# A change to a kernel

A Trainium2 kernel in raw Bass. Each change is traced through the code before it is run; then its result is given, and at the end why.

## The inputs

From the reference program:

~~~python
D_MODEL = 1024
BATCH = 1
SEQ = 256
DEPTH = 2
HEAD_DIM = 64
N_FOX = 6
N_DSA = 5
N_SB = 5
N_IDX_HEADS = 8
IDX_DIM = 64
TOPK_MAX = 256
N_MEM = 256
N_CA_HEADS = 4
CA_HEAD_DIM = 128
D_FF = 2816
ROPE_THETA = 10000.0
Q_BLOCK = 128
NORM_EPS = 1e-6
N_BRANCH = 3
HALF_STEP = 0.5
FGATE_BIAS_OFFSET = 3.0
FOX_W = N_FOX * HEAD_DIM
DSA_W = N_DSA * HEAD_DIM
SB_W = N_SB * HEAD_DIM
CA_W = N_CA_HEADS * CA_HEAD_DIM
IN_SPLITS = (3 * FOX_W, N_FOX, 3 * DSA_W, N_IDX_HEADS * IDX_DIM, IDX_DIM, N_IDX_HEADS, 3 * SB_W, N_BRANCH * D_MODEL)
D_IN = 3 * FOX_W + N_FOX + 3 * DSA_W + N_IDX_HEADS * IDX_DIM + IDX_DIM + N_IDX_HEADS + 3 * SB_W + N_BRANCH * D_MODEL
MIX_WIDTH = D_MODEL
SSD_HEADS = 8
SSD_HEAD_DIM = 64
SSD_INNER = SSD_HEADS * SSD_HEAD_DIM
SSD_GROUPS = 2
SSD_STATE = 128
SSD_CONV = 4
SSD_CHUNK = 256
SSD_XBC = SSD_INNER + 2 * SSD_GROUPS * SSD_STATE
SC_HEADS = 4
SC_HEAD_DIM = 64
SC_WIDTH = SC_HEADS * SC_HEAD_DIM
SC_CONV = 3
NSA_HEADS = 4
NSA_HEAD_DIM = 64
def setup_inputs(seed=0):
    out = dict(first_inputs(seed))
    for name, value in second_inputs(seed + 1).items():
        if name != "x":
            out[name + "_2"] = value
    return out
def setup_inputs(seed=0):
    import zlib
    import numpy as np
    out = dict(_drawn_inputs(seed))
    spreads = {}
    factors = {'ca_norm': 6.855,
     'mem_norm': 6.093,
     'ssd_d_2': 5.052,
     'ssd_norm_w_2': 3.205,
     'cmp_k_pos_2': 64.0,
     'cmp_v_pos_2': 28.475,
     'ffn_norm_w_2': 3.147,
     'ffn_conv_b_2': 3.199,
     'final_norm_w_2': 8.691,
     'ffn2_norm': 3.374}
    for name, (base, spread) in spreads.items():
        noise = np.random.default_rng([zlib.crc32(name.encode()), seed]).standard_normal(out[name].shape)
        drawn = base * np.exp(spread * noise) if base else spread * noise
        out[name] = jnp.asarray(drawn.astype(out[name].dtype))
    for name, factor in factors.items():
        out[name] = (out[name] * factor).astype(out[name].dtype)
    return out
~~~

## The kernel

This version passes the check below. Parts that the changes do not touch are left out, as marked.

~~~python
import numpy as np
import concourse.bass as bass
from concourse import mybir
import itertools
from contextlib import ExitStack
F32 = mybir.dt.float32
I32 = mybir.dt.int32
ALU = mybir.AluOpType
ACT = mybir.ActivationFunctionType
AX = mybir.AxisListType
P = 128
D = 1024
S = 256
T = S // P
C = D // P
# ... lines 16 to 95 left out
    def value(self, name):
        return self.n.get(name, 0)
class Banks:
    def __init__(self, n, where):
        self.n, self.where, self.queue = n, where, [(b, None) for b in range(4)]
# ... lines 101 to 105 left out
    def first(self, these):
        self.count(len(self.queue))
        self.queue.sort(key=lambda entry: these.index(entry[0]) if entry[0] in these else len(these))
# ... lines 109 to 112 left out
        b, _ = self.queue.pop(0)
# ... lines 114 to 124 left out
        self.queue = [(b, r) for b, r in self.queue if b < 4]
        return sorted(last.items())
    def set_free(self, queue):
        self.count(len(self.queue))
        self.queue = queue
    def all_free(self):
        self.count(len(self.queue))
        self.queue = [(b, None) for b, _ in self.queue]
    def released(self, name="dve_released"):
        return self.n.value(name) + sum(r == name for _, r in self.queue)
def build(nc, io, out, plan, found):
    const_at, _ = constants()
    n_const = sum(w for _, w in const_at.values())
    ctx = ExitStack()
    with ctx:
# ... lines 140 to 144 left out
        xg = sb("xg", [P, C, S])
        hT = sb("hT", [P, C, S])
        memN = sb("memN", [P, C, S])
        rbc = sb("rbc", [P, S])
# ... lines 149 to 152 left out
        arena = sb("arena", [P, 11100])
# ... lines 154 to 162 left out
        a4 = sb("a4", [P, 4, S])
        b4 = sb("b4", [P, 4, S])
# ... lines 165 to 167 left out
        bank = [ctx.enter_context(nc.psum_tensor(f"bank{i}", [P, 512], F32)) for i in range(8)]
# ... lines 169 to 174 left out
        class Carve:
            def __init__(self, t, at=0):
                self.t, self.at = t, at
            def __call__(self, *dims):
                w = int(np.prod(dims))
                v = self.t[:, self.at:self.at + w]
                self.at += w
                assert self.at <= self.t.shape[1]
                if len(dims) == 2:
                    return v.rearrange("p (a b) -> p a b", b=dims[1])
                if len(dims) == 3:
                    return v.rearrange("p (a b c) -> p a b c", b=dims[1], c=dims[2])
                return v
# ... lines 188 to 202 left out
        ca = Carve(arena)
# ... lines 204 to 212 left out
        ca = Carve(arena)
        cqT, ckT, cv, coT = ca(CA_H, S), ca(CA_H, S), ca(T, CA_W), ca(CA_H, S)
        value_parts = [ca(3, P) for _ in range(2)]
        ca = Carve(arena)
# ... lines 217 to 231 left out
        ca = Carve(arena)
        sums = [ca(4, 512) for _ in range(3)]
        out_rows = ca(T, D)
        ups, up_parts = ca(4, S), ca(2, S)
        ca = Carve(arena, 3 * 4 * 512)
        mem_rows, mem_sq = ca(T, D), ca(T, D)
        ang = mem_sq.rearrange("p t (f s) -> p t f s", s=S)[:, :, 0:2, :]
        trn = mem_sq.rearrange("p t (f s) -> p t f s", s=S)[:, :, 2:4, :]
        posf = ca(S)
        gate_places = {name: v_.rearrange("p (k two) s -> p k (two s)", two=2)
                       for name, v_ in (("xg", xg[:, :, :]), ("gates", gates[:, 16:24, :]), ("scores", ixs))}
        exp_warm = sb("exp_warm", [P, 1])
        gate_aside = [a4[:, :, :].rearrange("p a b -> p (a b)")[:, 3 * P * k:3 * P * (k + 1)] for k in range(2)]
# ... lines 245 to 250 stand in the diff
        head_places = [cg(4, 512) for _ in range(2)]
        head_kept = [e4[:, 0:2, :], a4[:, 2:4, :]]
        head_aside = e4[:, 2:4, :].rearrange("p a b -> p (a b)")
        cw = Carve(work, T * CA_H * S)
        memory_t = [cw(4, P) for _ in range(4)]
        cg = Carve(g3)
        mem_sums = [cg(4, 512) for _ in range(3)]
        Th = work[:, 22 * S:22 * S + 2048].rearrange("p (i c s) -> p i c s", i=4, s=P)
        snaps = [t_[:, :, :].rearrange("p a b -> p (a b)").rearrange("p (i s) -> p i s", s=P) for t_ in (dmask, topw)]
        cs_ = Carve(small)
        ms, rstd, nhalf = cs_(2), cs_(2), cs_(2)
# ... lines 262 to 273 left out
        sem = {name: ctx.enter_context(nc.semaphore(name)) for name in (
            [f"weights_in{r}" for r in range(RING)]
            + ["ident_in", "x_in0", "x_in1", "consts_in",
# ... lines 277 to 290 left out
               "xg_ready",
# ... lines 292 to 297 left out
               "gate_tapped", "up_raw", "up_tapped", "conv_done", "silu_done", "up_convolved", "up_summed",
               "sums_made", "pair_read", "pair_staged", "product_done", "snapped", "t_ready", "tg_ready", "turn_done", "turn_kept",
               "halves_turned", "turned_used", "keys_turned", "keys_doubled", "kv_doubled",
# ... lines 301 to 307 stand in the diff
               "gate_ready",
               "mem_squared", "mem_rstd_done", "mem_scaled", "mem_ready", "memg_ready", "memt_ready", "weighed",
# ... lines 310 to 316 left out
        where = {}
# ... lines 318 to 357 left out
        SETS = ((4, 3, 2), (5, 6, 7))
        FIRST_SET = (0, 3, 2)
        def ffn_banks(f, early):
            return [bank[k][:, 0:P] for k in (FIRST_SET if f == early == 0 else SETS[f % 2])]
# ... lines 362 to 370 stand in the diff
            return gains[:, 16 * i + 8 * l + c:16 * i + 8 * l + c + 1]
        def gain2(l, at, c=0):
# ... lines 373 to 383 left out
        def tok_parts(cols):
            parts, a = [], 0
            for o, w, _ in cols:
                parts.append((a, o, w))
# ... lines 388 to 394 left out
            return w[:, 0:js, 0, 0, :], w[:, 0:js, 1, 0, :], w[:, 0:js, 0, 1, :], w[:, 0:js, 1, 1, :]
        def sums_of(i, n_, js, place=sums):
# ... lines 397 to 403 stand in the diff
        class Loader:
            def __init__(self, sp, n):
                self.sp, self.n, self.g, self.used = sp, n, 0, [None] * RING
            def slot(self, used_by):
                last = self.used.pop(0)
                self.used.append(used_by)
# ... lines 410 to 419 left out
            def down(self, w, l, rows, order=None):
                slots = -(-rows // (2 * P))
                tail = slots - tail_of(slots)
                for k in range(slots):
                    r = self.slot(("down_used", 1) if k < tail else ("acc_done", 4 if k == tail else 0))
                    v = ring[r][:, :].rearrange("p (c n) -> p c n", n=D)
                    first = P * order[2 * k] if order else 2 * P * k
# ... lines 427 to 434 left out
            def first(self, w_gu, between):
                r = self.slot(("up_done", 2))
                v = ring[r][:, :].rearrange("p (c n) -> p c n", n=S)
                for half, done in enumerate(("first_in", f"weights_in{r}")):
                    for a, o in ((0, 0), (P, D_FF)):
                        self.sp.dma_start(v[:, 4 * half:4 * half + 4, a:a + P],
                                          w_gu[0, 512 * half:512 * half + 512, o:o + P]
                                          .rearrange("(c p) n -> p c n", p=P)).then_inc(sem[done], 16)
                    if half == 0:
                        between()
# ... lines 445 to 458 left out
            def down_s(self, w_down, l, passes, short=False):
                for half in range(2):
                    for js in passes:
# ... lines 462 to 465 left out
                        first = 2 * P * js[0]
# ... lines 467 to 578 left out
        def _(pe):
# ... lines 580 to 582 left out
            def free(kind, releaser="dve_released"):
                last = banks.oldest()
                if last:
                    pe.wait_ge(sem[last[0]], last[1])
                return bank[banks.take(kind, releaser)]
# ... lines 588 to 594 left out
                        pe.wait_ge(sem["xg_ready"], n("xg_ready"))
# ... lines 596 to 711 left out
                    pe.wait_ge(sem["head_sums"], n("head_sums"))
# ... lines 713 to 717 left out
                            pe.wait_ge(sem["head_turned"], ahead)
                        if a is s2:
                            pe.wait_ge(sem["head_sums"], n("head_sums"))
                        for c in range(4):
                            mm = pe.matmul(out_, a[:, c, :], b_[:, c, :], start=(c == 0), stop=(c == 3))
                    mm.then_inc(sem["head_done"], 1)
                pe.wait_ge(sem["t_ready"], n("t_ready"))
# ... lines 725 to 734 left out
                    pe.wait_ge(sem["sums_made"], 2 * i + 2)
# ... lines 736 to 738 left out
                        pe.wait_ge(sem["dve_released"], first_read)
# ... lines 740 to 763 left out
                pe.wait_ge(sem["sums_made"], 2 * i + 2)
# ... lines 765 to 871 left out
                    pe.wait_ge(sem["xg_ready"], n("xg_ready"))
# ... lines 873 to 877 left out
                    pe.wait_ge(sem["xg_ready"], n("xg_ready"))
# ... lines 879 to 881 left out
                            mm.then_inc(sem["up_done"], 1)
                norm_step(1)
            sums_in = [sums]
            def ffn_s(between=None, early=EARLY_S, sums_free=False):
# ... lines 886 to 901 left out
                            .then_inc(sem["up_done"], 1)
# ... lines 903 to 905 left out
                    pe.wait_ge(sem["t_ready"], n("t_ready"))
                b11, b12, b21, b22 = src[:, 0:4, 0:P], src[:, 0:4, P:S], src[:, 4:8, 0:P], src[:, 4:8, P:S]
                t1, t2, t3, t4 = (Th[:, k, :, :] for k in range(4))
                for f in range(early, N_F):
                    slots.next(2)
                    a11, a12, a21, a22 = blocks_up(slots.r)
                    i = len(sum_slots)
                    s1, s2, s3, s4 = sums_of(i, P, 4, sums_in[0])
                    ra, rb, rc = ffn_banks(f, early)
                    def ahead(k):
                        if k in (1, 2):
                            pe.wait_ge(sem["sums_made"], 2 * i + k)
                        if f == 1 and k == 1:
                            norm_step(1.5 if two_norms[0] else 1)
                            factors_in[0] = 5
                    if f > early:
                        pe.wait_ge(sem["gu_ready"], gu0 + f - 1)
                    snap0 = n.value("snapped")
                    if f == early == 0:
                        pe.wait_ge(sem["sums_made"], 2 * i + 2)
# ... lines 926 to 942 left out
            def first_products(blocks, weight_sums, halves, token_sums, tiles, snap0):
                a11, a12, a22 = blocks
# ... lines 945 to 947 left out
                ra, rb, rc = tiles
# ... lines 949 to 958 left out
                if low_first:
                    pe.wait_ge(sem["xg_ready"], x0 + 1)
                    part(ra, a11, b11, lo, True, False)
                    pe.wait_ge(sem["xg_ready"], x0 + 2)
                    part(ra, a11, b11, hi, False, True)
                    pe.wait_ge(sem["xg_ready"], x0 + 3)
                    part(rc, s4, b22, lo, True, False)
                    part(rb, a12, b21, lo, True, False)
                    pe.wait_ge(sem["xg_ready"], x0 + 4)
                    part(rc, s4, b22, hi, False, True)
                else:
                    pe.wait_ge(sem["xg_ready"], x0 + 2)
# ... lines 971 to 973 left out
                    pe.wait_ge(sem["xg_ready"], x0 + 4)
# ... lines 975 to 978 left out
                pe.wait_ge(sem["t_ready"], t0 + 1)
                pe.wait_ge(sem["snapped"], snap0 + 1)
                part(ra, s2, t2, all_, False, True)
                pe.wait_ge(sem["snapped"], snap0 + 2)
                part(rc, s1, t1, all_, False, True)
                pe.wait_ge(sem["t_ready"], t0 + 2)
                pe.wait_ge(sem["snapped"], snap0 + 3)
# ... lines 986 to 988 left out
                pe.wait_ge(sem["t_ready"], t0 + 3)
                pe.wait_ge(sem["snapped"], snap0 + 4)
                part(ra, a22, t4, all_, False, True)
            def products(seven, snap0, bank_read=None):
                for i, (a, b_, out_, snap, start) in enumerate(seven):
                    if bank_read:
                        bank_read(i)
                    if snap:
                        pe.wait_ge(sem["snapped"], snap0 + snap)
                    for c in range(4):
                        mm = pe.matmul(out_, a[:, c, :], b_[:, c, :], start=(start and c == 0), stop=(c == 3),
                                       skip_group_check=True)
                    mm.then_inc(sem["product_done"], 1)
            def ffn2_s():
                gu0, gate0, snap0 = n.value("gu_ready"), n.value("gate_ready"), n.value("snapped")
                for p, f in enumerate(ORDER2[:EARLY2]):
                    if p == EARLY2 - 1:
                        slots.next(2)
                        first_slot = (slots.r, slots.loaded)
                    view, loaded = slots.next(2)
                    view = view.rearrange("p (c n) -> p c n", n=S)
                    pe.wait_ge(*loaded)
                    for half in range(2 if f < 21 else 1):
# ... lines 1012 to 1018 stand in the diff
                    else:
                        slots.next(2)
                    a11, a12, a21, a22 = blocks_up(slots.r)
# ... lines 1022 to 1038 stand in the diff
                    pe.wait_ge(sem["gate_ready"], gate0 + len(ORDER2) - tiles)
                    pe.wait_ge(sem["snapped"], snap0 + 5 * (last_ - tiles))
                down_s(PASS, lambda: read(1), lambda: read(0), lambda: pe.wait_ge(sem["gu_ready"], gu0 + len(ORDER2)),
                       short=True)
                banks.all_free()
                n("gate_ready", len(ORDER2))
                n("snapped", 5 * last_)
                n("gu_ready", len(ORDER2))
                chunk_order[0] = (4, 5, 0, 1, 6, 7, 2, 3)
            def down_s(passes, first_banks, second_banks=None, all_gu=None, short=False):
                tg0, pairs_ = n.value("tg_ready"), passes[-1][-1] + 1
                for half in range(2):
# ... lines 1051 to 1054 left out
                    for js in passes:
                        slots.next(4 if short and js == passes[-1] else 2)
                        a11, a12, a21, a22 = blocks_down(slots.r, len(js))
                        i = len(sum_slots)
                        s1, s2, s3, s4 = sums_of(i, S, len(js), sums_in[0])
                        pe.wait_ge(sem["sums_made"], 2 * i + 2)
# ... lines 1061 to 1063 left out
                        def product(name, where_, part, k):
                            j = js[k]
                            moving = dict(P1=guT[:, 2 * j, 0:P], P2=guT[:, 2 * j + 1, 0:P], P3=guT[:, 2 * j + 1, P:S],
                                          P4=Tg[:, j, 3, :], P5=Tg[:, j, 0, :], P6=Tg[:, j, 1, :], P7=Tg[:, j, 2, :])[name]
                            for m in range(2):
                                mm = pe.matmul(bank[4 * half + where_][:, S * part + P * m:S * part + P * (m + 1)],
                                               stat[name][:, k, P * m:P * (m + 1)], moving,
                                               start=(j == 0 and part == 0 and m == 0), stop=(j == pairs_ - 1),
                                               skip_group_check=True)
                            return mm
# ... lines 1074 to 1213 left out
                        pe.wait_ge(sem["dve_released"], outputs_kept)
# ... lines 1215 to 1232 left out
                    pe.wait_ge(sem["sums_made"], 2 * i + 2)
# ... lines 1234 to 1236 left out
                        pe.wait_ge(sem["dve_released"], branches_read)
# ... lines 1238 to 1246 left out
                            pe.wait_ge(sem["t_ready"], all_merged - 1 if snap == 1 else all_merged)
                        if snap:
                            pe.wait_ge(sem["snapped"], snap0 + snap)
# ... lines 1250 to 1272 left out
                    def ahead(k):
                        if q == 0 and k == 4:
                            norm_step(0)
                        if q == 0 and k == 5:
                            pe.wait_ge(sem["pair_read"], read0)
                        if q == 1 and k == 0:
                            norm_step(1)
                        if q == 2 and k == 0:
                            pe.wait_ge(sem["t_ready"], n("t_ready"))
                        if q == 2 and k == 5:
                            pe.wait_ge(sem["pair_read"], read0 + 2)
                    pe.wait_ge(sem["sums_made"], 2 * i + 2)
# ... lines 1285 to 1311 left out
                    pe.wait_ge(sem["sums_made"], 2 * i + 2)
# ... lines 1313 to 1336 left out
                down(coT, CA_H, lambda k: (sem["dve_released"], weighed + k + 1))
# ... lines 1338 to 1393 left out
                pe.wait_ge(sem["dve_released"], banks.released())
# ... lines 1395 to 1434 left out
                pe.wait_ge(sem["dve_released"], keys_kept)
# ... lines 1436 to 1551 left out
            pe.wait_ge(sem["xg_ready"], n.value("xg_ready"))
# ... lines 1553 to 1560 left out
            pe.wait_ge(sem["xg_ready"], n.value("xg_ready"))
# ... lines 1562 to 1565 left out
        def _(act):
# ... lines 1567 to 1574 left out
                        act.activation(xg[:, 7, :], xT[:, 7, :], ACT.Copy, scale=gained(7)).then_inc(sem["xg_ready"], 1)
# ... lines 1576 to 1588 left out
                        act.activation(snaps[q % 2][:, k, :], src_, ACT.Copy).then_inc(sem["snapped"], 1)
# ... lines 1590 to 1617 left out
                act.wait_ge(sem["head_done"], n("head_done"))
# ... lines 1619 to 1622 left out
                    act.wait_ge(sem["head_added"], k0 + k)
                act.activation(head_aside[:, 0:3 * P], y_[:, 0:3 * P], ACT.Copy).then_inc(sem["act_released"], 1)
                act.drain().then_inc(sem["head_copied"], 1)
# ... lines 1626 to 1685 left out
                           .then_inc(sem["snapped"], 1)
# ... lines 1687 to 1736 left out
            def ffn_s(between=None, early=EARLY_S):
                def silu(f):
                    act.wait_ge(sem["gate_ready"], n("gate_ready"))
                    act.activation(e4[:, f % 4, :], a4[:, f % 4, :], ACT.Silu).then_inc(sem["gate_sigmoid"], 1)
# ... lines 1741 to 1746 left out
                for f in range(early, N_F):
                    ra, _, rc = ffn_banks(f, early)
                    keep = snaps[f % 2]
                    p0 = n.value("product_done")
                    for k, (product, src) in enumerate(((1, ra), (2, rc), (3, ra), (5, ra))):
                        if f and k == (3 if early or f == 1 else 2):
                            silu(f - 1)
                        act.wait_ge(sem["product_done"], p0 + product)
                        act.activation(keep[:, k, :], src, ACT.Copy).then_inc(sem["snapped"], 1)
# ... lines 1756 to 1759 left out
            def ffn2_s(l):
# ... lines 1761 to 1764 left out
                def gate_tap(p):
                    act.wait_ge(sem["gate_ready"], n("gate_ready"))
                    first_tap(e4[:, p % 4, :], a4[:, p % 4, :], p, 0).then_inc(sem["gate_tapped"], 1)
                def up_part(p, tap):
# ... lines 1769 to 1772 left out
                    if tap == 1:
                        act.wait_ge(sem["up_convolved"], n.value("up_convolved"))
                        n("up_convolved")
                    act.activation(up_parts[:, tap, :], b4[:, p % 4, :], ACT.Copy, scale=vecs2[:, l, c:c + 1])                       .then_inc(sem["up_tapped"], 1)
                def silu(p):
                    w = min(P, D_FF2 - ORDER2[p] * P)
                    act.wait_ge(sem["conv_done"], n("conv_done"))
                    act.activation(a4[P - w:P, p % 4, :], e4[0:w, p % 4, :], ACT.Silu).then_inc(sem["silu_done"], 1)
                for p in range(EARLY2 - 1):
                    gate_tap(p)
                    act.wait_ge(sem["up_raw"], n("up_raw"))
                    for tap in (2, 1, 0):
                        up_part(p, tap)
# ... lines 1786 to 1792 stand in the diff
                    keep = snaps[p % 2]
                    p0 = n.value("product_done")
                    def snap(k, product, src):
                        if p < len(ORDER2):
                            act.wait_ge(sem["product_done"], p0 + product)
                            act.activation(keep[:, k, :], src, ACT.Copy).then_inc(sem["snapped"], 1)
# ... lines 1799 to 1807 stand in the diff
                    if q:
# ... lines 1809 to 1815 stand in the diff
                        act.drain()
                        n("product_done", 7)
# ... lines 1818 to 1932 left out
                        act.activation(snaps[q % 2][:, k, :], src_, ACT.Copy).then_inc(sem["snapped"], 1)
# ... lines 1934 to 1994 left out
        def _(pool):
            n = Counts()
            def power(dst, src, w, done="rstd_done"):
                pool.wait_ge(sem["ms_done"], n("ms_done"))
                pool.tensor_tensor(dst, src, nhalf[:, 0:1].to_broadcast([P, w]), ALU.pow).then_inc(sem[done], 1)
# ... lines 2000 to 2022 left out
            def memory_sums():
                t1, t2, t3, t4 = memory_t
                b11, b12, b21, b22 = memG[:, 0:4, 0:P], memG[:, 0:4, P:S], memG[:, 4:8, 0:P], memG[:, 4:8, P:S]
# ... lines 2026 to 2033 left out
            def gate_turned():
                pool.wait_ge(sem["pairs_kept"], n("pairs_kept"))
                b11, b12, b21, b22 = hT[:, 0:4, 0:P], hT[:, 0:4, P:S], hT[:, 4:8, 0:P], hT[:, 4:8, P:S]
# ... lines 2037 to 2043 left out
            def sums_at(place, r, loaded):
                pool.wait_ge(sem[loaded[0]], loaded[1])
                a11, a12, a21, a22 = blocks_up(r)
# ... lines 2047 to 2064 left out
                sums_at("xg", *fox_slots[l]).then_inc(sem["fox_sums"], 1)
# ... lines 2066 to 2077 left out
            def head_turned(l):
                b11, b12, b21, b22 = xg[:, 0:4, 0:P], xg[:, 0:4, P:S], xg[:, 4:8, 0:P], xg[:, 4:8, P:S]
                t1, t2, t3, t4 = head_t
                pool.wait_ge(sem["xg_ready"], gained_at[l])
                pool.tensor_tensor(t1, b12, b11, ALU.subtract)
                pool.tensor_tensor(t3, b22, b12, ALU.subtract)
                pool.drain().then_inc(sem["head_turned"], 1)
# ... lines 2085 to 2087 left out
                pool.tensor_tensor(t4, b21, t2, ALU.subtract).then_inc(sem["head_turned"], 1)
            def head_adds(k):
                pool.wait_ge(sem["head_copied"], n("head_copied"))
                added(head_kept[k], head_aside)
                pool.drain().then_inc(sem["head_added"], 1)
# ... lines 2093 to 2121 left out
            def gates_spread():
                for f in range(N_F):
                    g = e4[:, f % 4, :]
                    pool.wait_ge(sem["gate_sigmoid"], n("gate_sigmoid"))
                    pool.tensor_tensor(g, g, rbc[:, :], ALU.mult).then_inc(sem["gate_spread"], 1)
# ... lines 2127 to 2132 left out
            for l in range(DEPTH):
# ... lines 2134 to 2158 left out
                for _ in range(2):
                    power(rstd[:, :], ms[:, :], 2)
                gates_spread()
            power(rstd[:, :], ms[:, :], 2)
# ... lines 2163 to 2168 stand in the diff
                    pool.tensor_tensor(d[:, 1:S], d[:, 1:S], up_parts[:, 1, 0:S - 1], ALU.add)
                    pool.drain()
                    pool.wait_ge(sem["up_tapped"], n("up_tapped"))
                    pool.tensor_tensor(d[:, 2:S], d[:, 2:S], up_parts[:, 0, 0:S - 2], ALU.add)                        .then_inc(sem["up_convolved"], 1)
                pool.memset(guT[0:HD, N_F - 1, :], 0.0)
                for p in range(EARLY2 - 1):
                    taps(p)
                due = [(max(ORDER2.index(2 * j), ORDER2.index(2 * j + 1)), j) for j in range(N_J)]
                for p in range(EARLY2, len(ORDER2)):
# ... lines 2178 to 2185 stand in the diff
                        turned_sum(j)
                    pool.drain()
# ... lines 2188 to 2191 left out
                n("gu_ready", len(ORDER2))
                n("snapped", 5 * (len(ORDER2) - EARLY2))
            def pair_turned():
                pool.wait_ge(sem["h_ready"], n("h_ready", 2))
                b11, b12, b21, b22 = hT[:, 0:4, 0:P], hT[:, 0:4, P:S], hT[:, 4:8, 0:P], hT[:, 4:8, P:S]
# ... lines 2197 to 2203 left out
            def pair_sums(l, k):
# ... lines 2205 to 2214 left out
                a11, a12, a21, a22 = blocks_up(r)
# ... lines 2216 to 2234 left out
            for l in range(DEPTH):
                if l:
                    power(rstd[:, :], ms[:, :], 2)
# ... lines 2238 to 2242 left out
                pair_sums(l, 2)
                pair_sums(l, 3)
# ... lines 2245 to 2251 stand in the diff
        def _(v):
            n = Counts()
# ... lines 2254 to 2257 left out
            def tt(out_, a, b, op):
                return v.tensor_tensor(out_, a, b, op)
# ... lines 2260 to 2270 left out
            def turn_x(step, cs):
                b11, b12, b21, b22 = xg[:, 0:4, 0:P], xg[:, 0:4, P:S], xg[:, 4:8, 0:P], xg[:, 4:8, P:S]
# ... lines 2273 to 2285 left out
            def boundary(kind, gained, scale=1.0, turn=False):
                for k in range(4):
# ... lines 2288 to 2290 left out
                    if kind == "turned":
                        ts(xg[:, 2 * k, :], b[:, 0, :], gained(2 * k), None, ALU.mult)
                        ts(xg[:, 2 * k + 1, :], b[:, 1, :], gained(2 * k + 1), None, ALU.mult)\
                            .then_inc(sem["xg_ready"], 1)
# ... lines 2295 to 2304 left out
                        .then_inc(sem["xg_ready"], 1)
# ... lines 2306 to 2311 left out
                                ins.then_inc(sem["t_ready"], 1)
# ... lines 2313 to 2403 left out
            def make_sums(between=None):
                i = made[0]
                made[0] += 1
                loaded, _, (r, js, place) = sum_slots[i]
                if i >= 3:
                    v.wait_ge(sem[sum_slots[i - 3][1][0]], sum_slots[i - 3][1][1])
                v.wait_ge(sem[loaded[0]], loaded[1])
                a11, a12, a21, a22 = blocks_up(r) if js is None else blocks_down(r, js)
                s1, s2, s3, s4 = sums_of(i, P, 4, place) if js is None else sums_of(i, S, js, place)
                tt(s1, a21, a22, ALU.add)
                tt(s3, a11, a21, ALU.subtract).then_inc(sem["sums_made"], 1)
                if between:
                    between()
                v.drain()
# ... lines 2418 to 2426 stand in the diff
                tt(t1, b12, b11, ALU.subtract)
                tt(t3, b22, b12, ALU.subtract)
                v.drain()
                tt(t2, b22, t1, ALU.subtract)
                v.drain()
                tt(t4, b21, t2, ALU.subtract).then_inc(sem["t_ready"], 1)
            def last_gains():
                v.tensor_copy(gains[:, 16:96], bank[4][:, S + 16:S + 96])
            def ffn_s(between=None, early_=EARLY_S, sums_free=False):
                def early_read(f):
                    j = f % 4
                    v.wait_ge(sem["up_done"], n("up_done"))
                    tt(a4[:, j, :], seen("dve", "up_done")[:, 0:S], rbc[:, :], ALU.mult)\
                        .then_inc(sem["dve_released"], 1)
                    v.drain().then_inc(sem["gate_ready"], 1)
                    v.wait_ge(sem["up_done"], n("up_done"))
                    tt(b4[:, j, :], seen("dve", "up_done")[:, 0:S], rbc[:, :], ALU.mult)\
                        .then_inc(sem["dve_released"], 1)
                def early(f):
# ... lines 2446 to 2448 left out
                    tt(guT[:, f, :], e4[:, j, :], b4[:, j, :], ALU.mult).then_inc(sem["gu_ready"], 1)
# ... lines 2450 to 2464 left out
                for f in range(early_, N_F):
                    j = f % 4
                    ra, rb, rc = ffn_banks(f, early_)
                    keep = snaps[f % 2]
                    p0, k0 = n.value("product_done"), n.value("snapped")
                    v.wait_ge(sem["snapped"], k0 + 3)
# ... lines 2471 to 2480 left out
                    ins.then_inc(sem["gate_ready"], 1)
                    def up_part():
                        v.wait_ge(sem["snapped"], k0 + 4)
# ... lines 2484 to 2506 left out
            def boundary_s(kind, gained, scale, rope=False, last_products=None, turn=False):
# ... lines 2508 to 2517 left out
                def half(p):
                    def product(where_, part):
                        return bank[4 * p + where_][:, S * part:S * (part + 1)].rearrange("p (m s) -> p m s", s=P)
# ... lines 2521 to 2550 left out
                            .then_inc(sem["xg_ready"], 1)
# ... lines 2552 to 2573 left out
                if turn:
                    v.drain()
                    v.wait_ge(sem["xg_ready"], n.value("xg_ready"))
                    for step in (1, 2, 3, 4):
                        ins = turn_x(step, slice(2, 4))
                        if ins:
                            ins.then_inc(sem["t_ready"], 1)
# ... lines 2581 to 2586 left out
                tt(hT[:, 0, :], hT[:, 0, :], hT[:, 1, :], ALU.add).then_inc(sem["sums_ready"], 1)
            def col(l, c):
                return vecs2[:, l, c:c + 1]
            def ffn2_s(l):
                def raw(p):
                    v.wait_ge(sem["up_done"], n("up_done"))
                    tt(a4[:, p % 4, :], seen("dve", "up_done")[:, 0:S], rbc[:, :], ALU.mult)\
                        .then_inc(sem["dve_released"], 1)
                    v.drain().then_inc(sem["gate_ready"], 1)
                    if ORDER2[p] < 21:
                        v.wait_ge(sem["up_done"], n("up_done"))
                        tt(b4[:, p % 4, :], seen("dve", "up_done")[:, 0:S], rbc[:, :], ALU.mult)\
                            .then_inc(sem["dve_released"], 1)
                        v.drain().then_inc(sem["up_raw"], 1)
                def conv(p):
                    d, src, c = e4[:, p % 4, :], a4[:, p % 4, :], 66 + ORDER2[p]
                    v.wait_ge(sem["gate_tapped"], n("gate_tapped"))
                    stt(d[:, 1:S], src[:, 0:S - 1], col(l, c + 44), d[:, 1:S], ALU.mult, ALU.add)
                    v.drain()
                    stt(d[:, 2:S], src[:, 0:S - 2], col(l, c), d[:, 2:S], ALU.mult, ALU.add).then_inc(sem["conv_done"], 1)
                def product(p):
                    f = ORDER2[p]
                    w = min(P, D_FF2 - f * P)
                    v.wait_ge(sem["silu_done"], n("silu_done"))
                    if w == P:
                        v.wait_ge(sem["up_convolved"], n("up_convolved"))
                        up_ = ups[:, p % 4, :]
                    else:
                        up_ = e4[P - w:P, p % 4, :]
# ... lines 2616 to 2629 stand in the diff
                    keep = snaps[p % 2]
                    p0, k0 = n.value("product_done"), n.value("snapped")
                    v.wait_ge(sem["snapped"], k0 + 3)
# ... lines 2633 to 2640 stand in the diff
                        make_sums()
                        product(p - 2)
                    conv(p)
                    n("product_done", 7)
                    n("snapped", 5)
                def last_products():
                    for p in (2, 1):
                        product(len(ORDER2) - p)
                return last_products
            roped_tiles = [0]
            def rotated(b, w, blk, xr_, dst, in_bank=True):
# ... lines 2652 to 2654 left out
                    ins.then_inc(sem["dve_released"], 1)
                tt(a4[0:w, 1, :], xr_[0:w, buf, :], rope[0:w, blk, 1, :], ALU.mult).then_inc(sem["turned_used"], 1)
# ... lines 2657 to 2661 left out
            def proj1(l):
                def head_sums(k):
                    r, loaded = head_slots[len(HEADS1) * l + k]
                    a11, a12, a21, a22 = blocks_up(r)
# ... lines 2666 to 2668 left out
                    tt(s3, a11, a21, ALU.subtract).then_inc(sem["head_sums"], 1)
# ... lines 2670 to 2673 left out
                    tt(s4, a12, s2, ALU.subtract).then_inc(sem["head_sums"], 1)
                    yield
                def head_normed(k):
                    v.wait_ge(sem["head_added"], len(HEADS1) * l + k + 1)
# ... lines 2678 to 2680 left out
                first = head_sums(0)
# ... lines 2682 to 2688 left out
                b11, b12, b21, b22 = hT[:, 0:4, 0:P], hT[:, 0:4, P:S], hT[:, 4:8, 0:P], hT[:, 4:8, P:S]
# ... lines 2690 to 2694 left out
                tt(t4, b21, t2, ALU.subtract).then_inc(sem["t_ready"], 1)
# ... lines 2696 to 2699 left out
                        ALU.mult, ALU.mult).then_inc(sem["dve_released"], 1)
# ... lines 2701 to 2711 left out
                for q, tiles in enumerate(PAIRS1):
                    ra, rb, rc = (bank[k][:, 0:P] for k in SETS[q % 2])
                    keep = snaps[q % 2]
# ... lines 2715 to 2721 left out
                    ahead = q >= len(PAIRS1) - 2
# ... lines 2723 to 2725 left out
                    v.wait_ge(sem["snapped"], k0 + 3)
# ... lines 2727 to 2735 left out
                    v.wait_ge(sem["snapped"], k0 + 4)
# ... lines 2737 to 2759 left out
                tt(hi, p45, p7.unsqueeze(1).to_broadcast([P, T, P]), ALU.add).then_inc(sem["dve_released"], 1)
# ... lines 2761 to 2771 left out
                        ins.then_inc(sem["dve_released"], 1)
# ... lines 2773 to 2779 left out
                 .then_inc(sem["dve_released"], 1)
                v.tensor_copy(gate_aside[q % 2], y_[:, 0:3 * P]).then_inc(sem["dve_released"], 1)
# ... lines 2782 to 2798 left out
                    v.tensor_copy(d[p0:p1, :], b[p0:p1, 0:S]).then_inc(sem["dve_released"], 1)
# ... lines 2800 to 2807 left out
                 .then_inc(sem["dve_released"], 1)
# ... lines 2809 to 2845 left out
                        .then_inc(sem["dve_released"], 1)
# ... lines 2847 to 2860 left out
                        ins.then_inc(sem["dve_released"], 1)
# ... lines 2862 to 2870 left out
                            .then_inc(sem["dve_released"], 1)
# ... lines 2872 to 2909 left out
                            .then_inc(sem["dve_released"], 1)
# ... lines 2911 to 2931 left out
                            .then_inc(sem["dve_released"], 1)
# ... lines 2933 to 2943 left out
                            ins.then_inc(sem["t_ready"], 1)
# ... lines 2945 to 3044 left out
                def conv(i, src):
                    d = xbc[:, i, :]
                    ts(d, src, taps(40 + i), taps(48 + i), ALU.mult, ALU.add)
                    for back in (1, 2, 3):
                        v.drain()
                        ins = stt(d[:, back:S], src[:, 0:S - back], taps(40 + i - 8 * back), d[:, back:S],
                                  ALU.mult, ALU.add)
                    return ins
# ... lines 3053 to 3328 left out
~~~

## The check

Each version is built for the chip and then run in the instruction-level simulator with its race detector on. The run must end, and the outputs must be finite and agree with the reference within bounds. A version can fail by a data race, a semaphore race, a deadlock, NaN or inf, wrong values, a read of memory that it has not written, or a refusal by the build. The simulator fills memory that was never written with NaN and refuses most reads of bytes that still belong to an earlier tile.

## Change 1, to the kernel above

~~~diff
--- before.py
+++ after.py
@@ -245,6 +245,8 @@
         pair_places = [v_[:, :, :].rearrange("p (k two) s -> p k (two s)", two=2) for v_ in (xg, memN, xg, memN)]
         pair_kept = [zE[:, 0:2, :], scm[:, 4:6, :], zE[:, 0:2, :], zE[:, 2:4, :]]
         pair_aside = [pair_aside[k] for k in (1, 0, 1, 2)]
+        ca = Carve(arena, 7680)
+        gained_t = [ca(4, P) for _ in range(4)]
         merged_t = [t_[:, a:a + 2, :].rearrange("p a (b s) -> p (a b) s", s=P) for t_ in (b4, e4) for a in (0, 2)]
         cg = Carve(g3)
         head_t = [cg(4, P) for _ in range(4)]
@@ -301,7 +303,7 @@
                "rstd2_done", "value_kept", "value_added", "tokens_kept", "first_sums", "first_paired", "first_kept", "first_added", "fox_sums", "fox_paired", "fox_kept", "fox_added",
                "h_ready",
                "gate_sigmoid", "gate_spread",
-               "head_turned", "head_sums", "head_done", "head_copied", "head_added",
+               "gained_turned", "head_turned", "head_sums", "head_done", "head_copied", "head_added",
                "pair_turned", "gained_used", "pair_sums", "pair_done", "pair_copied", "pair_added", "z_ready", "hidden_made",
                "pairs_kept", "scores_kept", "gate_turned", "gate_sums", "gate_paired", "gate_kept", "gate_kept_v", "gate_added",
                "gates_ready",
@@ -362,9 +364,9 @@
         MEM_SETS = ((6, 3, 7), (0, 2, 1), (4, 2, 5), (6, 3, 7))
         PASS = ((0,), (1, 2), (3, 4), (5, 6), (7, 8), (9, 10))
         LAST_ROWS = D_FF2 - P
-        ORDER2 = (0, 1, 21) + tuple(range(2, 21))
-        EARLY2 = 3
-        LOADS2 = (0, 1, 3, 2) + tuple(range(4, 22))
+        ORDER2 = (0, 21) + tuple(range(1, 21))
+        EARLY2 = 2
+        LOADS2 = (0, 2, 1) + tuple(range(3, 22))
         DOWN_P = (("P1", 0, 0), ("P6", 0, 1), ("P7", 1, 0), ("P4", 1, 1), ("P5", 2, 0), ("P3", 2, 1), ("P2", 3, 0))
         def gain(name, l, c=0):
             i = ("ffn1", "mix", "ca", "mem", "ffn2").index(name)
@@ -397,7 +399,7 @@
             return [place[i % 3][:, k, 0:js * n_].rearrange("p (j n) -> p j n", n=n_) for k in range(4)]
         def staged(q, j):
             return b4[:, 2 * j + q % 2, :]
-        sum_slots, gate_slots, pair_slots, first_slots, fox_slots, head_slots, gained_at = [], [], [], [], [], [], []
+        sum_slots, gate_slots, pair_slots, first_slots, fox_slots, head_slots, gained_at, gained_at2 = [], [], [], [], [], [], [], []
         def tail_of(slots):
             return min(2, slots)
         block = ctx.enter_context(nc.Block())
@@ -1012,7 +1014,7 @@
                         b = free("up_done")
                         up(b, view, half * P, P, xg, first=(p == 0 and half == 0)).then_inc(sem["up_done"], 1)
                         norm_step(2 * p + half)
-                pe.wait_ge(sem["t_ready"], n("t_ready"))
+                gained_at2.append(n.value("xg_ready"))
                 for q in range(len(ORDER2) - EARLY2):
                     if q == 0:
                         slots.r, slots.loaded = first_slot
@@ -1022,17 +1024,26 @@
                     i = len(sum_slots)
                     s1, s2, s3, s4 = sums_of(i, P, 4, sums_in[0])
                     ra, rb, rc = (bank[k][:, 0:P] for k in SETS[1 - q % 2])
-                    b11, b12, b21, b22 = hT[:, 0:4, 0:P], hT[:, 0:4, P:S], hT[:, 4:8, 0:P], hT[:, 4:8, P:S]
-                    t1, t2, t3, t4 = (Th[:, k, :, :] for k in range(4))
-                    pe.wait_ge(sem["sums_made"], 2 * i + 2)
+                    src = hT if q else xg
+                    b11, b12, b21, b22 = src[:, 0:4, 0:P], src[:, 0:4, P:S], src[:, 4:8, 0:P], src[:, 4:8, P:S]
+                    t1, t2, t3, t4 = (Th[:, k, :, :] for k in range(4)) if q else gained_t
+                    def ahead(k):
+                        if k in (1, 2):
+                            pe.wait_ge(sem["sums_made"], 2 * i + k)
+                        if q == 0 and k == 1:
+                            pe.wait_ge(sem["gained_turned"], n("gained_turned"))
+                    pe.wait_ge(sem[slots.loaded[0]], slots.loaded[1])
+                    if q == 0:
+                        pe.wait_ge(sem["gate_ready"], gate0 + 1)
                     if q == 1:
+                        pe.wait_ge(sem["t_ready"], n("t_ready"))
                         pe.wait_ge(sem["dve_released"], banks.released())
                     if q >= 2:
                         pe.wait_ge(sem["gate_ready"], gate0 + EARLY2 + q - 1)
                         pe.wait_ge(sem["snapped"], snap0 + 5 * (q - 1))
                     products(((a11, b11, ra, 0, True), (s1, t1, rc, 0, True), (s2, t2, ra, 1, False),
                               (s4, b22, rc, 2, False), (s3, t3, ra, 3, False), (a12, b21, rb, 0, True),
-                              (a22, t4, ra, 4, False)), snap0 + 5 * q)
+                              (a22, t4, ra, 4, False)), snap0 + 5 * q, ahead)
                     sum_slots.append((slots.loaded, ("product_done", n("product_done", 7)), (slots.r, None, sums_in[0])))
                 last_ = len(ORDER2) - EARLY2
                 def read(tiles):
@@ -1786,7 +1797,6 @@
                 for _ in range(2 * EARLY2 - 1):
                     n("up_done")
                     seen("act", "up_done")
-                silu(0)
                 for p in range(EARLY2, len(ORDER2) + 1):
                     q = p - EARLY2
                     ra, _, rc = (bank[k][:, 0:P] for k in SETS[1 - q % 2])
@@ -1799,9 +1809,7 @@
                     snap(0, 1, ra)
                     gate_tap(p - 1)
                     snap(1, 2, rc)
-                    if q == 0:
-                        silu(p - 2)
-                    else:
+                    if q:
                         act.wait_ge(sem["up_summed"], n("up_summed"))
                         up_part(p - 1, 2)
                     snap(2, 3, ra)
@@ -1809,7 +1817,11 @@
                         up_part(p - 1, 1)
                         up_part(p - 1, 0)
                     snap(3, 5, ra)
-                    silu(p - 1)
+                    if q == 1:
+                        silu(0)
+                        silu(1)
+                    if q:
+                        silu(p - 1)
                     if p < len(ORDER2):
                         act.wait_ge(sem["product_done"], p0 + 7)
                         act.activation(b4[:, p % 4, 0:P], ra, ACT.Copy).then_inc(sem["snapped"], 1)
@@ -2163,6 +2175,16 @@
             power(ms2[:, :], ms[:, :], 2)
             def ffn2_s(l):
                 gu0, snap0 = n.value("gu_ready"), n.value("snapped")
+                b11, b12, b21, b22 = xg[:, 0:4, 0:P], xg[:, 0:4, P:S], xg[:, 4:8, 0:P], xg[:, 4:8, P:S]
+                t1, t2, t3, t4 = gained_t
+                pool.wait_ge(sem["xg_ready"], gained_at2[l])
+                pool.tensor_tensor(t1, b12, b11, ALU.subtract)
+                pool.tensor_tensor(t3, b22, b12, ALU.subtract)
+                pool.drain()
+                power(rstd[:, :], ms[:, :], 2)
+                pool.tensor_tensor(t2, b22, t1, ALU.subtract)
+                pool.drain()
+                pool.tensor_tensor(t4, b21, t2, ALU.subtract).then_inc(sem["gained_turned"], 1)
                 def taps(p):
                     d = ups[:, p % 4, :]
                     pool.wait_ge(sem["up_tapped"], n("up_tapped"))
@@ -2178,8 +2200,12 @@
                     q = p - EARLY2
                     pool.wait_ge(sem["snapped"], snap0 + 5 * q + 4)
                     keep = snaps[p % 2]
-                    pool.tensor_tensor(b4[:, p % 4, P:S], keep[:, 3, :], keep[:, 1, :], ALU.add)\
-                        .then_inc(sem["up_summed"], 1)
+                    ins = pool.tensor_tensor(b4[:, p % 4, P:S], keep[:, 3, :], keep[:, 1, :], ALU.add)
+                    if q == 0:
+                        pool.drain()
+                        pool.wait_ge(sem["snapped"], snap0 + 5)
+                        ins = pool.tensor_tensor(b4[:, p % 4, :], b4[:, p % 4, :], rbc[:, :], ALU.mult)
+                    ins.then_inc(sem["up_summed"], 1)
                     if due[0][0] <= p - 3:
                         at, j = due.pop(0)
                         pool.wait_ge(sem["gu_ready"], gu0 + at + 1)
@@ -2245,7 +2271,6 @@
                 pair_adds(2)
                 pair_adds(3)
                 power(rstd[:, :], ms[:, :], 2)
-                power(rstd[:, :], ms[:, :], 2)
                 ffn2_s(l)
             power(rstd[:, :], ms[:, :], 2)
         @block.vector
@@ -2418,9 +2443,11 @@
                 tt(s2, s1, a11, ALU.subtract)
                 v.drain()
                 tt(s4, a12, s2, ALU.subtract).then_inc(sem["sums_made"], 1)
-            def turn_h(ts_=[Th[:, k, :, :] for k in range(4)]):
+            def turn_h(ts_=[Th[:, k, :, :] for k in range(4)], between=None):
                 for k in range(2):
                     tt(hT[:, 4 * k:4 * k + 4, :], xg[:, 4 * k:4 * k + 4, :], spread(4), ALU.mult)
+                if between:
+                    between()
                 v.drain()
                 b11, b12, b21, b22 = hT[:, 0:4, 0:P], hT[:, 0:4, P:S], hT[:, 4:8, 0:P], hT[:, 4:8, P:S]
                 t1, t2, t3, t4 = ts_
@@ -2616,14 +2643,9 @@
                     tt(guT[P - w:P, f, :], a4[P - w:P, p % 4, :], up_, ALU.mult).then_inc(sem["gu_ready"], 1)
                 row_factors(make_sums)
                 raw(0)
-                turn_h()
-                raw(1)
+                turn_h(between=lambda: raw(1))
+                make_sums()
                 conv(0)
-                raw(2)
-                conv(1)
-                make_sums()
-                product(0)
-                conv(2)
                 for p in range(EARLY2, len(ORDER2)):
                     j, q = p % 4, p - EARLY2
                     _, rb, rc = (bank[k][:, 0:P] for k in SETS[1 - q % 2])
@@ -2633,8 +2655,17 @@
                     v.wait_ge(sem["product_done"], p0 + 4)
                     tt(a4[:, j, P:S], keep[:, 2, :], rc, ALU.add)
                     v.wait_ge(sem["product_done"], p0 + 6)
-                    tt(a4[:, j, 0:P], keep[:, 0, :], rb, ALU.add).then_inc(sem["gate_ready"], 1)
-                    if p < len(ORDER2) - 1:
+                    ins = tt(a4[:, j, 0:P], keep[:, 0, :], rb, ALU.add)
+                    if q == 0:
+                        v.drain()
+                        ins = tt(a4[:, j, :], a4[:, j, :], rbc[:, :], ALU.mult)
+                    ins.then_inc(sem["gate_ready"], 1)
+                    if q == 0:
+                        make_sums()
+                        conv(1)
+                    elif p < len(ORDER2) - 1:
+                        if q == 1:
+                            product(0)
                         product(p - 2)
                         make_sums()
                     else:
~~~

### Trace

1. The diff, in order.
- `gained_t`: four `[P,4,128]` pieces carved from `arena` at column 7680.
- New semaphore `gained_turned`; new list `gained_at2`.
- `ORDER2`, `EARLY2` 3→2, and `LOADS2` reordered.
- PE `ffn2_s`: the `t_ready` wait moves from before the loop to q == 1. Trip q == 0 reads `xg` and `gained_t` instead of `hT` and `Th`. `ahead(k)` waits on `sums_made` and `gained_turned`; new waits on slot load and `gate_ready`.
- ACT: `silu(0)`, `silu(1)` move to q == 1; no silu at q == 0.
- Pool: writes t1, t3, runs `power`, writes t2, t4, then increments `gained_turned`. At q == 0 it scales `b4` by `rbc` after `snapped` + 5. One `power` moves from the caller into `ffn2_s`.
- DVE: `turn_h(between=...)`; `raw(2)` and some `conv`/`product` calls removed or moved; at q == 0 `a4` is scaled by `rbc`.

2. Order lists. `ORDER2 = (0, 21, 1..20)` has 22 entries. `LOADS2 = (0, 2, 1, 3..21)` indexes positions in it by its values: tile 0, tile 1, tile 21, tile 2, and so on. PE for p == 0 does `slots.next(2)`; at p == 1 (`EARLY2 - 1`) it first takes `first_slot`, then the slots for tile 21. That agrees with loads 0, 1, 21. Trip q == 0 uses `first_slot`, which is tile 1 = `ORDER2[2]`. Consistent.

3. Is `gained_at2` filled before Pool reads it? The PE body is traced before the Pool body, as the printed order shows, and it appends once per call, so `gained_at2[l]` exists.

4. Semaphore flow, for deadlock. Pool waits `xg_ready`, writes t1 and t3, then `power` waits `ms_done`, whose producers need nothing from t2 or t4. DVE `raw(0)` gives `gate_ready` gate0+1, which PE awaits before q == 0; the `up_done` for it was issued earlier by PE. `raw(1)` is tile 21, so it increments `gate_ready`, not `up_raw`. `conv(0)` follows `make_sums`, and PE's k = 1, 2 waits want 2i+1 and 2i+2. No cycle appears.

5. The q == 1 trip. DVE at q == 0 gives gate_ready gate0+3, then `make_sums`, `conv(1)`, `conv(2)`. `conv(2)` needs `gate_tap(2)`, which ACT does at p = 3 as `gate_tap(p - 1)`; before it ACT needs `snap(0, 1, ra)` of q == 1, which PE delivers after `t_ready` and the released banks. ACT then runs `silu(0)`, `silu(1)`, `silu(2)`, needing conv_done 1, 2, 3, all produced before DVE's q == 1 body. DVE's `product(0)` and `product(1)` at q == 1 wait on silu 1 and 2, after snaps ACT has already issued. PE's q == 2 waits gate0+2+2-1 = gate0+3, which is already given. The last trip keeps its old form. No deadlock is visible.

6. Scaling at q == 0. Is the product of unnormalised `xg` corrected? `b11..` come from `xg`; DVE multiplies all of `a4[:, j, :]` by `rbc` after a drain, and Pool does the same to `b4[:, p % 4, :]` after `snapped` snap0+5, the increment for the ACT copy of columns 0:P. ACT's q == 1 `up_part(p - 1, 2)` waits `up_summed`. The algebra holds, since `rbc` varies along the token axis of both.

7. Where does `gained_t` lie? Each piece is 4·128 = 512 columns: t1 7680–8191, t2 8192–8703, t3 8704–9215, t4 9216–9727. The arena has 11100 columns, so the assertion in `Carve` holds.

8. Who else owns those columns? The carve `ca = Carve(arena)`; `sums = [ca(4, 512) for _ in range(3)]` ends at 6144; `out_rows = ca(T, D)` takes 6144–8191; `ups, up_parts = ca(4, S), ca(2, S)` gives `ups` 8192–9215 and `up_parts` 9216–9727. Thus t2 is `ups[:, 0:2, :]`, t3 is `ups[:, 2:4, :]`, and t4 is exactly `up_parts`. The question is whether `ups` and `up_parts` are idle until PE's q == 0 products finish.

9. ACT's use for p = 0: `for p in range(EARLY2 - 1)` still runs once, waiting on `up_raw` and calling `up_part(0, tap)` for 2, 1, 0. The printed line for taps 1 and 0 writes `up_parts[:, tap, :]`. Its `up_convolved` wait uses the count before the call, so in layer 0 it asks for 0, and in layer 1 for the previous layer's total. Neither covers the new trip. `up_raw` comes from DVE `raw(0)`, before `turn_h`. Lines 1769–1772, the tap 2 branch, are not printed.

10. Against Pool: t2 and t4 are written after `power`, and t4 is announced by `gained_turned`, which only PE waits for. ACT's `up_parts` write depends on `rbc` through `raw(0)`, which can follow from the same `power` while Pool still computes t2 and t4. So the Pool write of t4 and the ACT write of 9216–9727 are unordered, on different engines with their own streams; the Trainium skill's architecture overview states that engines run in parallel and that unsynced access to one memory is a hazard.

11. Against PE: at q == 0 `(s2, t2, ra, 1, False)` and `(a22, t4, ra, 4, False)` read these columns. PE starts only after `gate_ready` gate0+1, inside `raw(0)`; the `up_raw` increment follows right after. ACT then writes `up_parts` with no wait on `product_done`, whose first waits come only in the later loop. Pool, after `gained_turned`, goes on to `taps(0)`, which waits only `up_tapped` and adds into `ups[:, 0, 1:S]`, columns 8193–8447, inside t2. It waits on no PE product either; the `snapped` wait comes after `taps`.

12. Could a chain order it by accident? ACT's early `up_part` calls precede its first `snap`, and PE's third product waits `snapped` snap0+1. So ACT's copies come ahead of PE's t2 and t4 reads: instead of protecting the values, that places the overwrite before the read. PE then reads conv parts, or a mixture, in t4. Pool's `taps(0)` add into t2 remains unordered with PE's t2 read, and Pool's t4 write with ACT's copy, as in steps 10 and 11. The correction to step 11 is that ACT against PE is ordered by the snap; the other two pairs are not.

13. Weighing. Two races stand on printed lines: Pool t4 against ACT `up_parts`, and Pool `ups` adds against PE's t2 read. Values in the first tile could also be wrong, but the detector is expected to report the unordered accesses first. The other waits trace through without a cycle. The forecast is a data race in the shared arena columns at the first trip of `ffn2_s`.

Verdict before the run: it fails with a data race (chance of passing: 5 in 100).

### Result

The version failed with a data race.

~~~text
RaceCondition: Single-core race (core 0)
WRITE(arena) without proper synchronization with prior op READ(arena) which is Pool instruction #483, but this WRITE is only synchronized with Pool instructions through #481.
Prior Instruction I-15949 :  PL TensorTensor out=[dt.float32@arena_set+9216:[[11100, 128], [1, 512]]] in=[dt.float32@xg_set+1024:[[2048, 128], [256, 4], [1, 128]], dt.float32@arena_set+8192:[[11100, 128], [1, 512]]] op=AluOpType.subtract  update:S[gained_turned]++1
Current Instruction I-14109 : ACT Activation wait:S[up_raw]>=1 out=[dt.float32@arena_set+8192:[[11100, 128], [1, 256]]] in=[dt.float32@b4_set:[[1024, 128], [1, 256]], dt.float32@vecs2_set+220:[[548, 128], [1, 1]], dt.float32@vecs2_set+176:[[548, 128], [1, 1]], 0] func=ActivationFunctionType.Identity 
Prior Instruction Traceback:
  File
~~~

## Trying a fix

Steps 8 to 10 found it: `gained_t` at 7680 overlaps `ups` and `up_parts`. Pool #483 (I-15949) writes t4 at 9216 and reads t2 at 8192; ACT I-14109, waiting only `up_raw`, writes `arena` 8192–8447. Starting at 6144 keeps all four pieces below `ups`. The traceback is cut.

~~~diff
--- before.py
+++ after.py
@@ -246,5 +246,5 @@
         pair_kept = [zE[:, 0:2, :], scm[:, 4:6, :], zE[:, 0:2, :], zE[:, 2:4, :]]
         pair_aside = [pair_aside[k] for k in (1, 0, 1, 2)]
-        ca = Carve(arena, 7680)
+        ca = Carve(arena, 6144)
         gained_t = [ca(4, P) for _ in range(4)]
         merged_t = [t_[:, a:a + 2, :].rearrange("p a (b s) -> p (a b) s", s=P) for t_ in (b4, e4) for a in (0, 2)]
~~~

The four pieces now fill 6144–8191, between `sums`, which ends at 6143, and `ups`, which starts at 8192. ACT's taps, Pool's `taps` and PE's reads no longer meet. The columns are those of `out_rows` and `mem_rows`, likely used only at the end and the start. A left-out carve of `arena` could still own 6144–7679, and a fault in the moved waits may have been hidden. The separation makes a pass likelier than not. Chance of passing: 79 in 100.

The patched version failed with a data race.

~~~text
PsumBankConflict: PSUM bank conflict (core 0): PE WRITE(bank2) and the earlier DVE READ(bank2) both use PSUM bank 2, partitions 0-31, and nothing orders them: the earlier instruction is DVE instruction #2639 and engine PE is only synchronized with DVE instructions through #2636. Two engines may not access one 2048-byte PSUM bank within the same 32-partition quadrant at the same time, reads included and whether or not their bytes overlap (here partitions 0-127 on DVE and 0-127 on PE): the bank is one single-ported RAM per partition and the hardware does not arbitrate. On trn2 the NEFF runs to completion and NRT reports TRAINIUM_NC_ERROR_TYPE_PSUM_COLLISION (NRT_EXEC_COMPLETED_WITH_ERR, code 1004), a colliding read can return corrupted data and a colliding Activation or DVE write is mostly dropped; measured for every pairing of a PE write, an Activation read or write and a DVE read or write in one block, clean across quadrants and across banks. Order the two with a semaphore wait, or put them on different banks. (neuron-cc's scheduler fences such pairs, in a pass concourse does not run
~~~

### A second try, on top of the first

The arena fault is gone; another now shows. Changing `EARLY2` from 3 to 2 raises the trip count from 19 to 20. The last trip, q = 19, therefore uses `SETS[0]`, banks 4, 3, 2, instead of banks 5, 6, 7. `down_s` writes banks 0 to 3 in its first half after `read(1)`, which leaves the last tile unread. DVE still reads `rc`, bank 2. The numbers likely fit: PE waits for the sums DVE makes at q = 18, ending at #2636; two instructions of `conv` follow, then the last tile's `rc` read, #2639. The message is cut at its end. A repair can have PE wait for the last tile before the first half; `read(0)` does that.

~~~diff
--- before.py
+++ after.py
@@ -1050,5 +1050,5 @@
                     pe.wait_ge(sem["gate_ready"], gate0 + len(ORDER2) - tiles)
                     pe.wait_ge(sem["snapped"], snap0 + 5 * (last_ - tiles))
-                down_s(PASS, lambda: read(1), lambda: read(0), lambda: pe.wait_ge(sem["gu_ready"], gu0 + len(ORDER2)),
+                down_s(PASS, lambda: read(0), lambda: read(0), lambda: pe.wait_ge(sem["gu_ready"], gu0 + len(ORDER2)),
                        short=True)
                 banks.all_free()
~~~

`read(0)` waits for the last `gate_ready` and all `snapped` increments, so DVE and ACT have left banks 2, 3 and 4. Those increments need only products PE has already issued, so no cycle should arise, and no count is consumed. Bank 4 in the second half stays covered. The remaining risk is another parity or slot assumption in left-out lines, or wrong values hidden so far, which leaves a pass likely but not certain. Chance of passing: 80 in 100.

The patched version passed the check.

The runs confirm that the arena repair removed the first race and that the two edits together pass; the patched version was not run on a chip. The patch cures both faults. It gives up the overlap of the first down half with the last tile's readout, and its wait for the last `snapped` increment, which stands for a read of bank 4, is more than a first half in banks 0 to 3 needs. When `first_banks` runs is a guess at left-out lines. "need only products PE has already issued" is too narrow: ACT's later last-trip snaps also follow waits for `up_summed` and `conv_done`, which Pool and DVE give. The run ended, so these waits close no cycle.

## Why change 1 failed

The deciding rule for the arena comes from the message and the code: a write must be ordered after an earlier read on another engine. In the original kernel the same ACT lines were safe, since the turned sums lay in `Th`, in `work`.

The second rule comes from the bank message, and the Trainium skill's PSUM page states it too: two engines may not use one bank in one quadrant at once, reads included. Before the change the last of 19 trips used banks 5, 6 and 7, so `read(1)` sufficed for a first half in banks 0 to 3.

A chip would be harmed by the overlap (not run). The architecture page says engines run in parallel and calls unsynced access a hazard. Even if ACT's early writes happen to land after t4 is made, they precede its first snap, and PE reads t2 only after that snap, so PE would multiply overwritten data.

The trace in hindsight. The forecast was right for the first fault. Steps 8 to 10 decided it. Step 10 named the t4 write against ACT's `up_parts` write; the message names the sibling pair, ACT's tap-2 write against a read of t2. Step 9 left tap 2 open as unprinted, and the message settles its target.

The trace missed the bank fault. Step 5 says "The last trip keeps its old form", which is false of its banks: the new `EARLY2` flips the parity of the last q.

Step 2 rested on how `LOADS2` is used, and step 4 on the producers of `ms_done`; both are left out. The further faults of steps 12 and 13, Pool's `taps(0)` against PE's t2 read and the overwritten operands, are absent from the patched version, whose pieces end at column 8191.

To carry over. When a change carves new scratch from a shared arena at a numeric offset, add up the column ranges of every other view there and check, for each overlap, that the first write of whichever owner comes later is ordered after the last use by the other. When it changes a trip count, recheck which of the alternating bank sets the last trip uses, and what the code after the loop waits for.
